# A change to a kernel

A Trainium2 kernel in raw Bass. Each change is traced through the code before it is run; then its result is given, and at the end why.

## The inputs

From the reference program:

~~~python
D_MODEL = 2048
BATCH = 1
SEQ = 256
DEPTH = 1
DEC_BATCH = 1
DEC_SEQ = 256
PAST_LEN = 128
RET_HEADS = 8
RET_DK = 128
RET_DV = 128
RET_QK = RET_HEADS * RET_DK
RET_WIDTH = RET_HEADS * RET_DV
CHUNK = 128
DIFF_HEADS = 8
DIFF_DQK = 64
DIFF_DV = 128
DIFF_QK = DIFF_HEADS * 2 * DIFF_DQK
DIFF_WIDTH = DIFF_HEADS * DIFF_DV
Q_BLOCK = 128
MIX_WIDTH = RET_WIDTH + DIFF_WIDTH
P_IN = 2 * RET_QK + 2 * RET_WIDTH + 2 * DIFF_QK + DIFF_WIDTH
PEER_HEADS = 8
PEER_NKEYS = 128
PEER_N = PEER_NKEYS * PEER_NKEYS
PEER_QDIM = 256
PEER_TOPK = 16
TOKEN_BLOCK = 128
EPS = 1e-6
kernel_name = "hybrid_retention_diffattn_peer_encoder"
_drawn_inputs = setup_inputs
def setup_inputs(seed: int = 0) -> dict:
    key = jax.random.key(seed)
    ks = jax.random.split(key, 32)
    f32 = jnp.float32
    nrm = lambda k, shape, s: jax.random.normal(k, shape, f32) * s
    base_logit = jnp.log(2.0 ** (5.0 + jnp.arange(RET_HEADS, dtype=f32)) - 1.0)
    return {
        "x_prompt": nrm(ks[0], (BATCH, SEQ, D_MODEL), 1.0),
        "x_sample": nrm(ks[1], (DEC_BATCH, DEC_SEQ, D_MODEL), 1.0),
        "c_prompt": nrm(ks[2], (BATCH, D_MODEL), 1.0),
        "c_sample": nrm(ks[3], (DEC_BATCH, D_MODEL), 1.0),
        "ada_w": nrm(ks[4], (DEPTH, D_MODEL, 6 * D_MODEL), 0.5 * D_MODEL ** -0.5),
        "ada_b": nrm(ks[5], (DEPTH, 6 * D_MODEL), 0.02),
        "mix_pre_w": 1.0 + nrm(ks[6], (DEPTH, D_MODEL), 0.02),
        "mix_post_w": 1.0 + nrm(ks[7], (DEPTH, D_MODEL), 0.02),
        "ffn_pre_w": 1.0 + nrm(ks[8], (DEPTH, D_MODEL), 0.02),
        "ffn_post_w": 1.0 + nrm(ks[9], (DEPTH, D_MODEL), 0.02),
        "w_in": nrm(ks[10], (DEPTH, D_MODEL, P_IN), D_MODEL ** -0.5),
        "w_out": nrm(ks[11], (DEPTH, MIX_WIDTH, D_MODEL), MIX_WIDTH ** -0.5),
        "ret_decay_fwd": base_logit[None] + nrm(ks[12], (DEPTH, RET_HEADS), 0.1),
        "ret_decay_bwd": base_logit[None] + nrm(ks[13], (DEPTH, RET_HEADS), 0.1),
        "ret_gn_w": 1.0 + nrm(ks[14], (DEPTH, RET_WIDTH), 0.02),
        "diff_lambda_q1": nrm(ks[15], (DEPTH, DIFF_DQK), 0.1),
        "diff_lambda_k1": nrm(ks[16], (DEPTH, DIFF_DQK), 0.1),
        "diff_lambda_q2": nrm(ks[17], (DEPTH, DIFF_DQK), 0.1),
        "diff_lambda_k2": nrm(ks[18], (DEPTH, DIFF_DQK), 0.1),
        "diff_subln_w": 1.0 + nrm(ks[19], (DEPTH, DIFF_DV), 0.02),
        "peer_w_query": nrm(ks[20], (DEPTH, D_MODEL, PEER_HEADS * PEER_QDIM), D_MODEL ** -0.5),
        "peer_sub_keys": nrm(ks[21], (DEPTH, PEER_HEADS, 2, PEER_NKEYS, PEER_QDIM // 2), (PEER_QDIM // 2) ** -0.5),
        "peer_u": nrm(ks[22], (DEPTH, PEER_N, D_MODEL), D_MODEL ** -0.5),
        "peer_v": nrm(ks[23], (DEPTH, PEER_N, D_MODEL), D_MODEL ** -0.5),
    }
def setup_inputs(seed=0):
    import zlib
    import numpy as np
    out = dict(_drawn_inputs(seed))
    spreads = {}
    factors = {'ffn_post_w': 8.0, 'ret_gn_w': 2.908}
    for name, (base, spread) in spreads.items():
        noise = np.random.default_rng([zlib.crc32(name.encode()), seed]).standard_normal(out[name].shape)
        drawn = base * np.exp(spread * noise) if base else spread * noise
        out[name] = __import__('jax').numpy.asarray(drawn.astype(out[name].dtype))
    for name, factor in factors.items():
        out[name] = (out[name] * factor).astype(out[name].dtype)
    return out
~~~

## The kernel

This version passes the check below. Parts that the changes do not touch are left out, as marked.

~~~python
import math
import numpy as np
P = 128
D = 2048
KD = D // P
SEQ = 256
GROUPS = 2
TPG = SEQ // P
NT = GROUPS * TPG
T = NT * P
HEADS = 8
DQK = 64
# ... lines 13 to 21 stand in the diff
LAM_INIT = 0.8 - 0.6 * math.exp(-0.3 * 0)
PEER_HEADS = 8
NKEYS = 128
TOPK = 16
SLOTS = PEER_HEADS * TOPK
WOC = 256
RSQRT_MAGIC = 0x5F3759DF
LOWEST = -3.0e38
XT = 32
# ... lines 31 to 40 left out
XSLOTS = SLOTS // XG
# ... lines 42 to 72 left out
def build_program(nc, x, ct, c_rows, ada_w, ada_wt, ada_b, rows, w_t, w_v, w_o, w_q, keys_t, decay, lams, post1, pre2, post2,
# ... lines 74 to 78 left out
    ALU, ACT, AX = mybir.AluOpType, mybir.ActivationFunctionType, mybir.AxisListType.X
    ds = bass.ds
    with ExitStack() as ctx:
# ... lines 82 to 91 left out
        def placed(name, at, shape, dtype=f32):
            return nc.alloc_sbuf_tensor_at("sb_" + name, shape, dtype, offset=base + 4 * at)
# ... lines 94 to 96 left out
        tops = sbuf("tops", [P, PIECE])
        ident = sbuf("ident", [P, P])
# ... lines 99 to 104 left out
        w_high = rounded("w_high", W0 + 2 * WT, [P, 2, WT])
        w_low = rounded("w_low", W0 + 4 * WT, [P, 2, WT])
        mix_out_sb = big_w[:, 6 * WT:6 * WT + 2 * T].rearrange("p (w t) -> p w t", w=2)
        o_sb = big_h[:, :].rearrange("p (t d) -> p t d", t=NT)
# ... lines 109 to 111 left out
            def take(n):
                at[0] += n
                assert at[0] <= arena.shape[1], at[0]
                return arena[:, at[0] - n:at[0]]
            return take
        take = carver(small)
        k_t, q_t, dk_t, dq_t = (take(T) for _ in range(4))
        vd = take(NT * 2 * P).rearrange("p (t m c) -> p t m c", t=NT, m=2)
        e_g = take(NT * P).rearrange("p (t c) -> p t c", t=NT)
        gate = take(NT * P).rearrange("p (t c) -> p t c", t=NT)
# ... lines 122 to 125 left out
        soft = take(4 * 512).rearrange("p (u m k) -> p u m k", u=4, m=2)
        attn = take(4 * SEQ).rearrange("p (u k) -> p u k", u=4)
        attn_t = take(4 * SEQ).rearrange("p (u s q) -> p u s q", u=4, s=TPG)
        alibi = take(2 * SEQ).rearrange("p (t k) -> p t k", t=TPG)
# ... lines 130 to 137 left out
        col_ring = big_x[:, GROUPS * D:GROUPS * D + 4 * PIECE].rearrange("p (r d) -> p r d", r=4)
# ... lines 139 to 141 left out
        post1_sb, pre2_sb = (small[:, i * D:(i + 1) * D] for i in (1, 2))
# ... lines 143 to 161 left out
        g_ring = placed("g_ring", at, [P, 2, NSTAGE, 2 * STAGE])
        gelu_sb = placed("gelu_sb", at + 4 * ND, [P, 2, ND])
        take = carver(placed("route_a", at, [P, D // 2]))
        top_if = take(2 * NT * TOPK).rearrange("p (m t k) -> p m t k", m=2, t=NT)
# ... lines 166 to 171 stand in the diff
        gates_a = take(SLOTS)
# ... lines 173 to 176 left out
        SM = sum(sizes)
# ... lines 178 to 184 left out
        take = carver(placed("route_b", at, [P, 7 * D // 2]))
# ... lines 186 to 211 left out
        take = carver(tiny)
        ss_x = take(8)
        rstd_x = take(8)
        nt_a, nt_b, nt_y = take(8), take(8), take(8)
# ... lines 216 to 222 left out
        bn6 = take(NT * 6).rearrange("p (t s) -> p t s", t=NT)
        mv = take(NT * 2).rearrange("p (t s) -> p t s", t=NT)
        nmax = take(4 * 2).rearrange("p (u m) -> p u m", u=4)
# ... lines 226 to 229 left out
        ss_out = take(4)
# ... lines 231 to 251 stand in the diff
            h2_hi h2_lo g_fin bs_t bs_ev g_hot g_mm g_ev g_out0 g_out1 g_quarter0 g_quarter1 g_quarter2 g_quarter3
# ... lines 253 to 255 left out
        S = {n: semaphore("s_" + n) for n in names}
        block = ctx.enter_context(nc.Block())
        def wait(eng, name, value):
            if not isinstance(value, int) or value > 0:
                eng.wait_ge(S[name], value)
        def wait_alone(eng, name, value):
            wait(eng, name, value)
            eng.sem_inc(S["spare"], 1)
# ... lines 264 to 268 left out
        def _(sp):
# ... lines 270 to 287 left out
            sp.dma_start(silu_d.rearrange("g (k p) -> (g k) p", p=P), silu_r).then_inc(S["silu_out"], 16)
# ... lines 289 to 296 left out
            sp.wait_ge(S["silu_out"], 16)
            for g in range(GROUPS):
                sp.dma_start(cols_in[g * 2 * KD:(g + 1) * 2 * KD, :],
                             mod_d[g, 0:2 * D].rearrange("(r c) -> r c", c=P)).then_inc(S["cols_in"], 16)
            def piece_load(h, n):
                wait(sp, "w_low", 8 * h + n - 1)
                if n < 4:
                    sp.dma_start(w_raw[:, n % 2, :], w_t[ds(h, 1), n].rearrange("a p k c -> p (a k c)")).then_inc(S[f"w_in{n % 2}"], 16)
                else:
                    sp.dma_start(w_raw[:, n % 2, 0:WV], w_v[ds(h, 1), n - 4].rearrange("a p k c -> p (a k c)"))\
                        .then_inc(S[f"w_in{n % 2}"], 16)
# ... lines 308 to 314 stand in the diff
                for w in range(2):
                    sp.dma_start(mix_d[w, ds(a, 1)].rearrange("a p t -> p (a t)"), mix_out_sb[:, w, :]).then_inc(S["mix_out"], 16)
            def head_loads(h, first=False, second=False, last=False):
                for n in range(8):
                    if n == 0 and not first:
                        wait(sp, "dif_sd", 4 * (h - 1))
                        sp.dma_start(alibi, alibi_c[ds(h - 1, 1)].rearrange("a p t k -> p (a t) k")).then_inc(S["alibi_in"], 16)
# ... lines 322 to 324 left out
                        piece_load(h + 1, n - 6)
# ... lines 326 to 332 stand in the diff
            sp.wait_ge(S["lg_rdy"], 1)
            sp.dma_start(dist, dist_c).then_inc(S["rows_in"], 16)
            sp.wait_ge(S["xtr"], KD)
            for g in range(GROUPS):
                sp.dma_start(silu_b[:, g, :], silu_d[g:g + 1, :].partition_broadcast(P)).then_inc(S["silu_in"], 16)
            sp.wait_ge(S["silu_in"], 32)
# ... lines 339 to 343 left out
            sp.wait_ge(S["dif_sd"], 4 * (HEADS - 1))
            sp.dma_start(alibi, alibi_c[HEADS - 1]).then_inc(S["alibi_in"], 16)
            mix_store(HEADS - 2)
            def wo_load(b, half):
                wait(sp, "w_low", 8 * HEADS + 2 * b + half - 1)
                sp.dma_start(w_raw[:, half, :], w_o[ds(b, 1), half].rearrange("a p k n -> p (a k n)")).then_inc(S[f"w_in{half}"], 16)
            for half in range(2):
                wo_load(0, half)
            sp.wait_ge(S["proj"], 8 * HEADS)
# ... lines 353 to 355 left out
            def mix_load(heads):
                sp.wait_ge(S["mix_out"], 32 * heads.stop)
                for w in range(2):
                    sp.dma_start(mix_t[:, w * HEADS + heads.start:w * HEADS + heads.stop, :], mix_d[w, heads].rearrange("a p t -> p a t"))\
                        .then_inc(S["mix_in"], 16)
# ... lines 361 to 383 stand in the diff
            for t in range(NT):
# ... lines 385 to 404 left out
            for a in range(XG):
                sp.dma_start(h2x[a * XT:(a + 1) * XT, :], o_sb[P - XT:P, NT - 1, :]).then_inc(S["h2x_in"], 16)
# ... lines 407 to 410 left out
            sp.wait_ge(S["h2x_in"], 16 * XG)
# ... lines 412 to 420 stand in the diff
                    sp.dma_start(g_d[n], stage[n % 2][:, :, :].rearrange("p i c -> p (i c)")).then_inc(S[f"g_out{n % 2}"], 16)
# ... lines 422 to 439 left out
            for a in range(XG):
                part, cols_ = slice(a * XT, (a + 1) * XT), slice(a * XSLOTS, (a + 1) * XSLOTS)
# ... lines 442 to 477 left out
        def _(pe):
# ... lines 479 to 509 left out
            def project(h, n):
                wait(pe, "w_low", 8 * h + n + 1)
                r = n % 2
                if n < 4:
                    wait(pe, "gate", 4 * (h - 1) + n + 1)
# ... lines 515 to 518 left out
                else:
                    for t in range(NT):
                        if n == 4:
                            wait(pe, "proj_ev", 8 * h + t + 1)
                        for kk in range(KD // 4):
                            k = (n - 4) * KD // 4 + kk
# ... lines 525 to 531 stand in the diff
                for s in range(TPG):
# ... lines 533 to 535 left out
            def dif_scores(a, u):
                g, m = groups_of(u)
                wait(pe, "proj_ev", 8 * a + 4)
# ... lines 539 to 547 left out
            def ret_values(a, g):
                wait(pe, "dif_sd", 4 * a + g + 1)
                wait(pe, "ret_pd", 2 * a + g + 1)
                wait(pe, "proj_ev", 8 * a + 6 + 2 * g)
# ... lines 552 to 555 left out
                last.then_inc(S["ret_v"], 1)
            def dif_transposes(a, u):
                wait(pe, "dif_c", 4 * a + u + 1)
                if u < 2:
                    wait(pe, "dif_sd", 4 * a + u + 3)
                else:
                    wait(pe, "dif_te", 4 * a + u - 1)
                for s in range(TPG):
                    last = nc.tensor.transpose(bank(4 + u % 2)[:, s * P:(s + 1) * P], attn[:, u, s * P:(s + 1) * P], ident[:, :])
                last.then_inc(S["dif_t"], 1)
            def dif_values(a, u):
# ... lines 567 to 573 stand in the diff
                    last = mm(bank(6 + u % 2)[:, 0:P], attn_t[:, u, s, :], vd[:, g * TPG + s, 1, :],
                              start=s == 0, stop=s == TPG - 1)
                last.then_inc(S["dif_v"], 1)
# ... lines 577 to 583 stand in the diff
                for t in range(NT):
                    last = nc.tensor.transpose(bank(4 + w)[:, t * P:(t + 1) * P], src[:, t, :], ident[:, :])
                last.then_inc(S["out_t"], 1)
            def head_step(h, a):
# ... lines 588 to 590 left out
                def step(f, *units):
                    if a is not None:
                        for u in units:
                            f(a, u)
# ... lines 595 to 617 left out
            def wo_block(b, r):
                for half in range(2):
                    wait(pe, "w_low", 8 * HEADS + 2 * b + half + 1)
                    for t in range(NT):
                        for kk in range(KD // 2):
                            k, c, toks = half * KD // 2 + kk, slice(kk * WOC, (kk + 1) * WOC), slice(t * P, (t + 1) * P)
                            last = split_products(bank(4 * r + t)[:, 0:WOC], ((mix_hi[:, k, toks], mix_lo[:, k, toks]),
                                                                              (w_high[:, half, c], w_low[:, half, c])),
                                                  k == 0, k == KD - 1)
                        if half:
                            last.then_inc(S["wo_mm"], 1)
                    if not half:
# ... lines 630 to 636 stand in the diff
            wo_block(1, 1)
            with pe.Fori(1, D // WOC // 2) as i:
                for r in range(2):
                    wait(pe, "wo_dve" if r else "wo_act", NT * i)
                    wo_block(2 * i + r, r)
            pe.wait_ge(S["wo_act"], NT * D // WOC // 2)
# ... lines 643 to 661 left out
            def key_scores(hd):
                for m in range(2):
                    wait(pe, "q_ev", 2 * hd + m + 1)
                    wait(pe, "sc_dve", 2 * (hd - 2) + m + 1)
# ... lines 666 to 671 left out
            for hd in range(PEER_HEADS):
# ... lines 673 to 678 stand in the diff
                acc = bank(r[1])[:, 0:ND]
# ... lines 680 to 682 left out
                if i < 2 * KD:
                    kk, part = i // 2, h2_lo if i % 2 else h2_hi
# ... lines 685 to 772 left out
        def _(act):
            acti = nc.scalar.activation
# ... lines 775 to 778 left out
            acti(lg_t[0], lg_t[0], ACT.Exp, scale=-1.0).then_inc(S["lg_e"], 1)
            act.wait_ge(S["lam_e"], 1)
            acti(lam_dot[:, 0:2], lam_dot[:, 0:2], ACT.Exp).then_inc(S["lam_e"], 1)
            for t in range(NT):
                act.wait_ge(S["x_in"], 16 * NT)
                wait(act, "sumsq", t)
                acti(psum[:, 4 * NB:8 * NB], x_sb[:, t, :], ACT.Square, accum_out=ss_x[:, t:t + 1]).then_inc(S["sumsq"], 1)
            act.wait_ge(S["colsT"], 1)
            acti(cols[:, 0:SUB + 1], bank(3)[:, 0:SUB + 1], ACT.Copy).then_inc(S["cols_ev"], 1)
            act.wait_ge(S["a1_cols"], 1)
            for k in range(KD):
                act.wait_ge(S["h_tmp"], k + 1)
                acti(h_hi[:, k, :], h_tmp[:, k % 2, :], ACT.Copy).then_inc(S["h_high"], 1)
            def split_high(h, n):
                wait(act, f"w_in{n % 2}", 16 * (4 * h + n // 2 + 1))
                wait(act, "proj", 8 * h + n - 1)
                w = WT if n < 4 else WV
                acti(w_high[:, n % 2, 0:w], w_raw[:, n % 2, 0:w], ACT.Copy).then_inc(S["w_high"], 1)
            def decay_exp(a):
                act.wait_ge(S["dlog"], a + 1)
# ... lines 799 to 805 stand in the diff
                    acti(dst, bank(n), ACT.Copy, scale=P ** -0.5 if n == 0 else 1.0).then_inc(S["proj_ev"], 1)
                else:
                    t = n - 4
                    g = t // TPG
                    wait(act, "ret_v", 2 * (h - 1) + g + 1)
                    wait(act, "dif_v", 4 * (h - 1) + 2 * g + 2)
                    wait(act, "gate", 4 * (h - 1) + t + 1)
                    v = bank(t)[:, 0:3 * P].rearrange("p (m c) -> p m c", m=3)
                    acti(vd[:, t, :, :], v[:, 0:3:2, :], ACT.Copy)
                    acti(e_g[:, t, :], v[:, 1, :], ACT.Exp, scale=-1.0).then_inc(S["proj_ev"], 1)
# ... lines 816 to 822 stand in the diff
                wait(act, "dif_t", 4 * a + u + 1)
                wait(act, "dif_v", 4 * (a - 1) + u + 1)
                acti(attn_t[:, u, :, :], bank(4 + u % 2)[:, 0:SEQ].rearrange("p (s q) -> p s q", s=TPG), ACT.Copy)\
# ... lines 826 to 830 left out
            def out_evacuate(a, w):
                if not (isinstance(a, int) and a == 0):
                    wait_alone(act, "mix_out", 32 * a)
                wait_alone(act, "out_t", 2 * a + w + 1)
                scale = sub_w if w else cols[:, ds(GN + a, 1)]
                acti(mix_out_sb[:, w, :], bank(4 + w), ACT.Copy, scale=scale).then_inc(S["out_te"], 1)
            def head_step(h, a, last=False):
# ... lines 838 to 848 left out
                def step(f, *units):
                    if a is not None:
                        for u in units:
                            f(a, u)
# ... lines 853 to 999 left out
            for t in range(NT):
# ... lines 1001 to 1004 left out
                acti(gather_ring[:, 2, :], y, ACT.Square, accum_out=ss_out[:, t:t + 1]).then_inc(S["sq_done"], 1)
        @block.vector
        def _(dve):
            vec = nc.vector
            chain = [0]
            def link(ins):
                chain[0] += 1
                ins.then_inc(S["dve"], 1)
                dve.wait_ge(S["dve"], chain[0])
# ... lines 1014 to 1022 left out
# ... lines 1023 to 1033 stand in the diff
            vec.tensor_tensor(silu_c, silu_c, silu_e, ALU.mult).then_inc(S["silu"], 1)
            dve.wait_ge(S["silu_e"], 2)
            link(vec.tensor_scalar(silu_re, silu_re, 1.0, None, ALU.add))
            link(vec.reciprocal(silu_re, silu_re))
            vec.tensor_tensor(silu_r, silu_r, silu_re, ALU.mult).then_inc(S["silu_rows"], 1)
# ... lines 1039 to 1054 left out
            for n in range(2):
                last = vec.tensor_tensor_reduce(out=lam_in[:, 2 * n, :], in0=lam_in[:, 2 * n, :], in1=lam_in[:, 2 * n + 1, :],
                                                scale=1.0, scalar=0.0, op0=ALU.mult, op1=ALU.add, accum_out=lam_dot[:, n:n + 1])
# ... lines 1058 to 1097 left out
            def decay_logs(a, link):
                wait(dve, "dtab", a)
                dve.sem_inc(S["spare"], 1)
                link(vec.tensor_copy(lg_h, lg_all[:, ds(2 * a, 2)]))
                link(vec.tensor_scalar(decay_log, dist[:, 1, :], lg_h[:, 1:2], None, ALU.mult))
                vec.scalar_tensor_tensor(decay_log, dist[:, 0, :], lg_h[:, 0:1], decay_log, ALU.mult, ALU.add).then_inc(S["dlog"], 1)
            def ret_decay(a, g, link):
                wait(dve, "ret_s", 2 * a + g + 1)
                wait(dve, "dtab", a + 1)
                wait(dve, "ret_v", 2 * (a - 1) + g + 1)
# ... lines 1108 to 1111 left out
            def dif_soft(a, u, link):
                g, m = groups_of(u)
                units = slice(g * TPG, (g + 1) * TPG)
# ... lines 1115 to 1125 stand in the diff
                link(vec.reciprocal(coef[:, u, :], esum[:, u, :]))
                vec.tensor_scalar(coef[:, u, 1:2], coef[:, u, 1:2], lam[:, 0:1], None, ALU.mult)
# ... lines 1128 to 1151 stand in the diff
                link(vec.tensor_scalar(nt_a[:, 0:2], dif_ss[:, 2 * pair:2 * pair + 2], 1.0 / P, EPS, ALU.mult, ALU.add))
                rsqrt(link, nt_y[:, 4:6], nt_a[:, 0:2], nt_y[:, 0:2], nt_b[:, 0:2])
                for j in range(2):
                    vec.tensor_scalar(diff_o[:, 2 * pair + j, :], bank(6 + j)[:, 0:P], nt_y[:, 4 + j:5 + j], None, ALU.mult)\
# ... lines 1156 to 1180 stand in the diff
                        for u in units:
                            f(a, u, link)
                def late(*pieces):
                    if h is not None:
                        late_pieces(h, pieces)
                def gates_of(*tiles):
                    if h is not None:
                        for t in tiles:
# ... lines 1189 to 1207 stand in the diff
                    decay_logs(h, link)
            def plain(ins, alone=False):
                link(ins)
# ... lines 1211 to 1217 stand in the diff
                c.done()
            chain[0] += (HEADS - 2) * PER_HEAD
            dve.sem_inc(S["late_cols"], 1)
# ... lines 1221 to 1227 stand in the diff
                    dve.wait_ge(S["mix_hi"], 2 * n + w + 1)
                    vec.tensor_tensor(mix_lo[:, ks, :], mix_t[:, ks, :], mix_hi[:, ks, :].bitcast(f32), ALU.subtract)\
                        .then_inc(S["mix_lo"], 1)
# ... lines 1231 to 1242 stand in the diff
            link(vec.tensor_scalar(nt_a[:, 0:NT], ss_x[:, 0:NT], 1.0 / D, EPS, ALU.mult, ALU.add))
            rsqrt(link, rstd_x[:, 0:NT], nt_a[:, 0:NT], nt_y[:, 0:NT], nt_b[:, 0:NT])
            for g in range(GROUPS):
                gate1_sb, scale2_sb, shift2_sb = coefs[g]
                dve.wait_ge(S["coef"], 2 * GROUPS)
                if g:
                    dve.wait_ge(S["shift2_in"], 16)
                for tt in range(TPG):
# ... lines 1251 to 1253 left out
                    vec.tensor_tensor(x_sb[:, t, :], x_sb[:, t, :], o_sb[:, t, :], ALU.add).then_inc(S["x1"], 1)
# ... lines 1255 to 1281 left out
            def route_head(hd):
                r = hd % 2
                wait(dve, "dec", hd - 1)
                for m in range(2):
                    b = bank(2 + m + 4 * r)
                    wait(dve, "sc_mm", 2 * hd + m + 1)
                    top16(lambda t: b[:, t * P:(t + 1) * P], lambda t: masked[:, t, 0:NKEYS], top_v[:, m], top_i[:, r, m], link)\
                        .then_inc(S["sc_dve"], 1)
                wait(dve, "sc_dve", 2 * hd + 2)
# ... lines 1291 to 1298 left out
            for hd in range(PEER_HEADS):
                route_head(hd)
                if hd == 0:
# ... lines 1302 to 1307 stand in the diff
            dve.wait_ge(S["route"], PEER_HEADS)
            by_head, by_head_e = (a.rearrange("p t (h k) -> p (t h) k", k=TOPK) for a in (gates, gates_e))
            heads_all = [P, NT * PEER_HEADS, TOPK]
            vec.tensor_tensor(by_head_e, by_head, by_head[:, :, 0:1].to_broadcast(heads_all), ALU.subtract).then_inc(S["gl_in"], 1)
# ... lines 1312 to 1431 left out
        def _(pool):
# ... lines 1433 to 1444 left out
            def link(ins):
                steps[0] += 1
                ins.then_inc(S["pool"], 1)
                pool.wait_ge(S["pool"], steps[0])
            for hd in range(PEER_HEADS):
# ... lines 1450 to 1461 left out
                pool.sem_inc(S["dec"], 1)
# ... lines 1463 to 1475 left out
def constants():
    s = np.arange(P)[:, None]
    rel = np.arange(384)[None, :] - P - s
    dist = np.stack([np.maximum(rel, 0), np.maximum(-rel, 0)], 1).astype(np.float32)
# ... lines 1480 to 1486 stand in the diff
    w_in = i["w_in"][0].reshape(KD, P, 7, HEADS, P)
    rq, rk, rv, rg, dq, dk, dv = (w_in[:, :, n] for n in range(7))
    def blocks(w, n):
        return w.reshape(KD, P, w.shape[1] // n, n).transpose(2, 1, 0, 3)
    a = {
        "x": np.concatenate([i["x_prompt"][0], i["x_sample"][0]], 0),
# ... lines 1493 to 1499 stand in the diff
        "w_v": np.stack([rv, rg, dv], 3).transpose(2, 0, 1, 3, 4).reshape(HEADS, 4, 4, P, 3 * P).transpose(0, 1, 3, 2, 4),
        "w_o": blocks(i["w_out"][0], WOC).reshape(D // WOC, P, 2, KD // 2, WOC).transpose(0, 2, 1, 3, 4),
        "w_q": blocks(i["peer_w_query"][0], P).reshape(PEER_HEADS, 2, P, KD, P),
        "keys_t": i["peer_sub_keys"][0].transpose(3, 0, 1, 2).reshape(P, -1),
# ... lines 1504 to 1511 left out
def kernel(**inputs):
# ... lines 1513 to 1523 left out
    mod_d = nc.dram_tensor("mod_scratch", (GROUPS, MODS * D), mybir.dt.float32).ap()
    silu_d = nc.dram_tensor("silu_scratch", (GROUPS, D), mybir.dt.float32).ap()
# ... lines 1526 to 1531 left out
~~~

## The check

Each version is built for the chip and then run in the instruction-level simulator with its race detector on. The run must end, and the outputs must be finite and agree with the reference within bounds. A version can fail by a data race, a semaphore race, a deadlock, NaN or inf, wrong values, a read of memory that it has not written, or a refusal by the build. The simulator fills memory that was never written with NaN and refuses most reads of bytes that still belong to an earlier tile.

## Change 1, to the kernel above

~~~diff
--- before.py
+++ after.py
@@ -13,9 +13,11 @@
 MODS = 6
 NB = 512
 ADA_BLOCKS = 2 * D // NB
-LATE = (MODS - 2) * KD
+LATE = 3 * KD
+HEAD_COLS = LATE // 8
 PIECE = D // 2
-PIECES = 2 * LATE // 8
+PIECES = 2 * HEAD_COLS
+LAST_PIECES = 2 * KD
 WT = KD * P
 WV = KD // 4 * 3 * P
 EPS = 1e-6
@@ -166,6 +168,7 @@
         part_f = take(2 * NT * TOPK).rearrange("p (m t k) -> p m t k", m=2, t=NT)
         eidx_last = take(SLOTS).bitcast(u32)
         pair_id = take(2 * SLOTS).rearrange("p (t s) -> p t s", t=2)
+        gate2_bias, gate2_rows = take(P)[0:GROUPS * KD, :], take(P)[0:GROUPS * KD, :]
         at += 6 * ND
         take = carver(placed("kept", at, [P, 512]))
         eidx_a = take(SLOTS).bitcast(u32)
@@ -231,21 +234,24 @@
         dif_ss = take(4)
         sub_w = take(1)
         late_all = take(SLOTS)
-        mod_cols = late_all.rearrange("p (g c) -> p g c", g=GROUPS)
-        mod_part = take(4 * 8).rearrange("p (s g c) -> p s g c", s=2, g=GROUPS)
+        mod_cols = late_all[:, 0:GROUPS * LATE].rearrange("p (g c) -> p g c", g=GROUPS)
+        gate2_cols = late_all[:, GROUPS * LATE:SLOTS].rearrange("p (g c) -> p g c", g=GROUPS)
+        mod_part = take(4 * KD).rearrange("p (s g c) -> p s g c", s=2, g=GROUPS)
         h_tmp = ret_out[:, :].rearrange("p (r t) -> p r t", r=2)
         take = carver(ret_out)
         ret_o = take(NT * P).rearrange("p (t c) -> p t c", t=NT)
         diff_o = take(NT * P).rearrange("p (t c) -> p t c", t=NT)
         products = tops[:, :]
-        mod_bias, mod_late = tops[:, 0:P], tops[:, P:2 * P]
+        mod_bias, mod_late = tops[0:GROUPS * LATE, 0:P], tops[0:GROUPS * LATE, P:2 * P]
+        silu_w = [placed(f"silu_w{g}", a, [P, D])[:, :] for g, a in enumerate((SM, SM + 5 * D))]
+        col_ring_w = placed("col_ring_w", SM + D, [P, 2, PIECE])
         psum = ctx.enter_context(nc.psum_tensor("ps_all", [P, 8 * NB], f32))
         def bank(i):
             return psum[:, i * NB:(i + 1) * NB]
         names = """consts rows_in x_in cols_in sumsq silu_e silu colsT cols_ev a1_cols lg_e lam_e lg_rdy
-            silu_rows silu_out silu_in col_in0 col_in1 col_in2 col_in3 col_a col_used late_cols late_t late_row late_out bias_in
+            silu_rows silu_out silu_in col_in0 col_in1 col_in2 col_in3 col_a col_used late_cols late_t late_row late_out bias_in silu_w gate2_cols gate2_t gate2_bias gate2_row gate2_out
             ada_in0 ada_in1 ada_mm ada_row mod_out0 mod_out1 xs xtr h_tmp h_high h_low
-            w_in0 w_in1 w_high w_low mix_out mix_in alibi_in proj proj_ev gate
+            w_in0 w_in1 w_high w_low mix_out mix_in alibi_in proj proj_v proj_ev gate
             dlog dtab ret_s ret_pd ret_v ret_n dif_s dif_sd dif_m dif_e dif_c dif_t dif_te dif_v dif_sq dif_n out_t out_te
             mix_hi mix_lo wo_half wo_mm wo_act wo_dve coef_in gate1_in shift2_in coef o_sq x1 x1_sq h2 h2tr h2tr_ev
             wq_a wq_b wq_in0 wq_in1 wq_in2 wq_in3 key_in q_mm q_ev sc_mm sc_dve route dec gl_in gl_exp
@@ -308,7 +314,7 @@
             def col_load(h, n):
                 if not (isinstance(h, int) and h == 0 and n < 4):
                     wait(sp, "col_used", h * PIECES + n - 3)
-                sp.dma_start(col_ring[:, n % 4, :], ada_wt[ds(h, 1), n // 2, :, n % 2, :].rearrange("a p k -> p (a k)"))\
+                sp.dma_start(col_ring[:, n % 4, :], ada_wt[ds(h * HEAD_COLS + n // 2, 1), :, n % 2, :].rearrange("a p k -> p (a k)"))\
                     .then_inc(S[f"col_in{n % 4}"], 16)
             def mix_store(a):
                 sp.wait_ge(S["out_te"], 2 * a + 2)
@@ -326,7 +332,8 @@
                     if n == 1 and not first and not second:
                         mix_store(h - 2)
                     for c in range(2):
-                        col_load(h, 2 * n + c)
+                        if 2 * n + c < PIECES:
+                            col_load(h, 2 * n + c)
             for n in range(2):
                 piece_load(0, n)
             sp.wait_ge(S["cols_ev"], 1)
@@ -361,23 +368,32 @@
             mix_load(slice(0, HEADS - 1))
             sp.wait_ge(S["col_used"], HEADS * PIECES)
             for g in range(GROUPS):
-                sp.dma_start(mod_bias[g * LATE:(g + 1) * LATE, :], ada_b[0, 2 * D:MODS * D].rearrange("(c p) -> c p", p=P))\
+                sp.dma_start(mod_bias[g * LATE:(g + 1) * LATE, :], ada_b[0, 2 * D:5 * D].rearrange("(c p) -> c p", p=P))\
                     .then_inc(S["bias_in"], 16)
             mix_store(HEADS - 1)
             mix_load(slice(HEADS - 1, HEADS))
             sp.wait_ge(S["late_row"], 1)
             for g in range(GROUPS):
-                sp.dma_start(mod_d[g, 2 * D:MODS * D].rearrange("(c p) -> c p", p=P), mod_late[g * LATE:(g + 1) * LATE, :])\
+                sp.dma_start(mod_d[g, 2 * D:5 * D].rearrange("(c p) -> c p", p=P), mod_late[g * LATE:(g + 1) * LATE, :])\
                     .then_inc(S["late_out"], 16)
             sp.wait_ge(S["late_out"], 32)
             sp.wait_ge(S["out_te"], 2 * HEADS)
-            sp.dma_start(post1_sb, post1.partition_broadcast(P)).then_inc(S["coef_in"], 16)
+            for g in range(GROUPS):
+                sp.dma_start(silu_w[g], silu_d[g:g + 1, :].partition_broadcast(P)).then_inc(S["silu_w"], 16)
+            def last_col_load(n):
+                wait(sp, "col_used", HEADS * PIECES + n - 1)
+                sp.dma_start(col_ring_w[:, n % 2, :], ada_wt[LATE + n // 2, :, n % 2, :]).then_inc(S[f"col_in{n % 2}"], 16)
+            for n in range(2):
+                last_col_load(n)
             sp.dma_start(pre2_sb, pre2.partition_broadcast(P)).then_inc(S["coef_in"], 16)
             for g, n in ((1, 0), (1, 1), (0, 2)):
                 coef_load(g, n).then_inc(S["coef_in"], 16)
-            with sp.Fori(1, D // WOC) as b:
-                for half in range(2):
-                    wo_load(b, half)
+            for n in range(2, 2 * (D // WOC)):
+                wo_load(n // 2, n % 2)
+                for c in range(2 * n - 2, 2 * n if n < 2 * (D // WOC) - 1 else LAST_PIECES):
+                    last_col_load(c)
+            sp.wait_ge(S["col_used"], HEADS * PIECES + LAST_PIECES)
+            sp.dma_start(post1_sb, post1.partition_broadcast(P)).then_inc(S["coef_in"], 16)
             sp.wait_ge(S["wo_mm"], D // WOC * NT)
             for n in range(2):
                 coef_load(0, n).then_inc(S["gate1_in"], 16)
@@ -412,9 +428,18 @@
             query_load(5)
             for k in range(RAW):
                 unit_load(k)
+            for g in range(GROUPS):
+                sp.dma_start(gate2_bias[g * KD:(g + 1) * KD, :], ada_b[0, 5 * D:MODS * D].rearrange("(c p) -> c p", p=P))\
+                    .then_inc(S["gate2_bias"], 16)
             for n in range(6, 2 * PEER_HEADS):
                 sp.wait_ge(S["q_mm"], n - 3)
                 query_load(n)
+                if n == 9:
+                    sp.wait_ge(S["gate2_row"], 1)
+                    for g in range(GROUPS):
+                        sp.dma_start(mod_d[g, 5 * D:MODS * D].rearrange("(c p) -> c p", p=P), gate2_rows[g * KD:(g + 1) * KD, :])\
+                            .then_inc(S["gate2_out"], 16)
+            sp.wait_ge(S["gate2_out"], 16 * GROUPS)
             def stage_store(n):
                 sp.wait_ge(S["g_ev"], PER_STAGE * (n + 1))
                 if n < NSTAGE - 1:
@@ -525,7 +550,13 @@
                             c, toks = slice(kk * 3 * P, (kk + 1) * 3 * P), slice(t * P, (t + 1) * P)
                             last = split_products(bank(t)[:, 0:3 * P], ((h_hi[:, k, toks], h_lo[:, k, toks]),
                                                                         (w_high[:, r, c], w_low[:, r, c])), k == 0, k == KD - 1)
-                last.then_inc(S["proj"], 1)
+                        if n == 7:
+                            last.then_inc(S["proj_v"], 1)
+                if n < 7:
+                    last.then_inc(S["proj"], 1)
+                else:
+                    wait(pe, "proj_v", NT * h + NT)
+                    pe.sem_inc(S["proj"], 1)
             def ret_scores(a, g):
                 wait(pe, "proj_ev", 8 * a + 2)
                 wait(pe, "out_te", 2 * (a - 1) + g + 1)
@@ -567,7 +598,7 @@
                 g, qt = groups_of(u)
                 wait(pe, "dif_te", 4 * a + u + 1)
                 if u < 2:
-                    wait(pe, "ret_n", 2 * a + u + 1)
+                    wait(pe, "ret_n", a + 1)
                 else:
                     wait(pe, "dif_n", 4 * a + u - 1)
                 for s in range(TPG):
@@ -577,7 +608,7 @@
             def out_transposes(a, w):
                 wait(pe, "dif_te", 4 * a + 3 + w)
                 if w == 0:
-                    wait(pe, "ret_n", 2 * a + 2)
+                    wait(pe, "ret_n", a + 1)
                 else:
                     wait(pe, "dif_n", 4 * a + 4)
                 src = diff_o if w else ret_o
@@ -630,7 +661,7 @@
                         last.then_inc(S["wo_half"], 1)
             pe.wait_ge(S["out_te"], 2 * HEADS)
             pe.wait_ge(S["late_cols"], 1)
-            nc.tensor.transpose(bank(7)[:, 0:P], late_all, ident[:, :]).then_inc(S["late_t"], 1)
+            nc.tensor.transpose(bank(7)[0:GROUPS * LATE, 0:P], late_all[:, 0:GROUPS * LATE], ident[:, :]).then_inc(S["late_t"], 1)
             pe.wait_ge(S["mix_lo"], 4)
             wo_block(0, 0)
             pe.wait_ge(S["late_row"], 1)
@@ -673,6 +704,10 @@
                 query(hd, 0)
                 if hd:
                     key_scores(hd - 1)
+                if hd == 1:
+                    pe.wait_ge(S["gate2_cols"], 1)
+                    nc.tensor.transpose(bank(4)[0:GROUPS * KD, 0:P], late_all[:, GROUPS * LATE:SLOTS], ident[:, :])\
+                        .then_inc(S["gate2_t"], 1)
                 query(hd, 1)
             key_scores(PEER_HEADS - 1)
             def up_product(k, b, i, place, r):
@@ -799,7 +834,10 @@
                 wait(act, "ret_pd", 2 * a)
                 acti(decay_tab, decay_log, ACT.Exp).then_inc(S["dtab"], 1)
             def evacuate(h, n):
-                wait(act, "proj", 8 * h + min(n + 1, 4) if n < 4 else 8 * h + 8)
+                if n < 4:
+                    wait(act, "proj", 8 * h + n + 1)
+                else:
+                    wait(act, "proj_v", NT * h + n - 3)
                 if n < 4:
                     wait(act, "ret_s" if n < 2 else "dif_s", 2 * h if n < 2 else 4 * h)
                     dst = (k_t, q_t, dk_t, dq_t)[n]
@@ -816,7 +854,7 @@
             def soft_exp(a, u):
                 wait(act, "dif_m", 4 * a + u // TPG * TPG + 2)
                 for m in range(2):
-                    last = acti(soft[:, u, m, :], soft[:, u, m, :], ACT.Exp, scale=DQK ** -0.5, bias=nmax[:, u, m:m + 1],
+                    last = acti(soft[:, u, m, :], soft[:, u, m, :], ACT.Exp, bias=nmax[:, u, m:m + 1],
                                 accum_out=esum[:, u, m:m + 1])
                 last.then_inc(S["dif_e"], 1)
             def attn_evacuate(a, u):
@@ -1023,11 +1061,11 @@
             def rsqrt(link, out_, v, y, a):
                 link(vec.tensor_scalar(a.bitcast(i32), v.bitcast(i32), 1, None, ALU.logical_shift_right))
                 link(vec.tensor_scalar(y.bitcast(i32), a.bitcast(i32), -1.0, float(RSQRT_MAGIC), ALU.mult, ALU.add))
-                for n in range(4):
+                for n in range(3):
                     link(vec.scalar_tensor_tensor(a, y, -0.5, y, ALU.mult, ALU.mult))
-                    link(vec.tensor_tensor(a, a, v, ALU.mult))
-                    link(vec.scalar_tensor_tensor(out_ if n == 3 else y, a, 1.5, y, ALU.add, ALU.mult))
-            RSQRT = 14
+                    link(vec.scalar_tensor_tensor(a, a, 1.0, v, ALU.mult, ALU.mult))
+                    link(vec.scalar_tensor_tensor(out_ if n == 2 else y, a, 1.5, y, ALU.add, ALU.mult))
+            RSQRT = 11
             dve.wait_ge(S["silu_e"], 1)
             link(vec.tensor_scalar(silu_e, silu_e, 1.0, None, ALU.add))
             link(vec.reciprocal(silu_e, silu_e))
@@ -1115,11 +1153,10 @@
                 wait(dve, "alibi_in", 16 * (a + 1))
                 wait(dve, "dif_s", 4 * a + u + 1)
                 b = bank(6 + u if u < 2 else 2 + u)
-                vec.tensor_tensor(soft[:, units, m, :], b.rearrange("p (t k) -> p t k", t=TPG), alibi, ALU.add)\
-                    .then_inc(S["dif_sd"], 1)
+                vec.scalar_tensor_tensor(soft[:, units, m, :], b.rearrange("p (t k) -> p t k", t=TPG), DQK ** -0.5, alibi,
+                                         ALU.mult, ALU.add).then_inc(S["dif_sd"], 1)
                 wait(dve, "dif_sd", 4 * a + u + 1)
-                link(vec.tensor_reduce(nmax[:, units, m], soft[:, units, m, :], axis=AX, op=ALU.max, negate=True))
-                vec.tensor_scalar(nmax[:, units, m], nmax[:, units, m], DQK ** -0.5, None, ALU.mult).then_inc(S["dif_m"], 1)
+                vec.tensor_reduce(nmax[:, units, m], soft[:, units, m, :], axis=AX, op=ALU.max, negate=True).then_inc(S["dif_m"], 1)
             def dif_combine(a, u, link):
                 wait(dve, "dif_e", 4 * a + u + 1)
                 wait(dve, "dif_t", 4 * (a - 1) + u + 1)
@@ -1128,24 +1165,23 @@
                 link(vec.tensor_scalar(attn[:, u, :], soft[:, u, 0, :], coef[:, u, 0:1], None, ALU.mult))
                 vec.scalar_tensor_tensor(attn[:, u, :], soft[:, u, 1, :], coef[:, u, 1:2], attn[:, u, :], ALU.mult, ALU.add)\
                     .then_inc(S["dif_c"], 1)
-            def ret_norm(a, g, link):
-                wait(dve, "ret_v", 2 * a + g + 1)
+            def ret_norm(a, link):
+                wait(dve, "ret_v", 2 * a + GROUPS)
                 wait(dve, "out_t", 2 * a)
-                for tt in range(TPG):
-                    last = vec.bn_stats(bn6[:, g * TPG + tt, :], bank(6 + g)[:, tt * P:(tt + 1) * P])
+                for t in range(NT):
+                    last = vec.bn_stats(bn6[:, t, :], bank(6 + t // TPG)[:, t % TPG * P:(t % TPG + 1) * P])
                 link(last, alone=True)
-                for tt in range(TPG):
-                    last = vec.bn_aggr(mv[:, g * TPG + tt, :], bn6[:, g * TPG + tt, :])
+                for t in range(NT):
+                    last = vec.bn_aggr(mv[:, t, :], bn6[:, t, :])
                 link(last)
-                link(vec.tensor_scalar(nt_a[:, 0:TPG], mv[:, g * TPG:(g + 1) * TPG, 1], EPS, None, ALU.add))
-                rsqrt(link, nt_y[:, 4:4 + TPG], nt_a[:, 0:TPG], nt_y[:, 0:TPG], nt_b[:, 0:TPG])
-                for tt in range(TPG):
-                    t = g * TPG + tt
-                    last = vec.tensor_scalar(ret_o[:, t, :], bank(6 + g)[:, tt * P:(tt + 1) * P], mv[:, t, 0:1],
-                                             nt_y[:, 4 + tt:5 + tt], ALU.subtract, ALU.mult)
+                link(vec.tensor_scalar(nt_a[:, 0:NT], mv[:, :, 1], EPS, None, ALU.add))
+                rsqrt(link, nt_y[:, 4:4 + NT], nt_a[:, 0:NT], nt_y[:, 0:NT], nt_b[:, 0:NT])
+                for t in range(NT):
+                    last = vec.tensor_scalar(ret_o[:, t, :], bank(6 + t // TPG)[:, t % TPG * P:(t % TPG + 1) * P], mv[:, t, 0:1],
+                                             nt_y[:, 4 + t:5 + t], ALU.subtract, ALU.mult)
                 link(last)
-                vec.tensor_tensor(ret_o[:, g * TPG:(g + 1) * TPG, :], ret_o[:, g * TPG:(g + 1) * TPG, :],
-                                  gate[:, g * TPG:(g + 1) * TPG, :], ALU.mult).then_inc(S["ret_n"], 1)
+                vec.scalar_tensor_tensor(ret_o.rearrange("p t c -> p (t c)"), ret_o.rearrange("p t c -> p (t c)"), 1.0,
+                                         gate.rearrange("p t c -> p (t c)"), ALU.mult, ALU.mult).then_inc(S["ret_n"], 1)
             def dif_norm(a, pair, link):
                 wait(dve, "dif_sq", 4 * a + 2 * pair + 2)
                 wait(dve, "out_t", 2 * a)
@@ -1156,25 +1192,27 @@
                         .then_inc(S["dif_n"], 1)
             def silu_gate(h, t, link):
                 wait(dve, "proj_ev", 8 * h + 5 + t)
-                link(vec.tensor_scalar(e_g[:, t, :], e_g[:, t, :], 1.0, None, ALU.add))
+                link(vec.scalar_tensor_tensor(e_g[:, t, :], e_g[:, t, :], 1.0, e_g[:, t, :], ALU.add, ALU.max))
                 link(vec.reciprocal(e_g[:, t, :], e_g[:, t, :]))
                 vec.tensor_tensor(gate[:, t, :], e_g[:, t, :], bank(t)[:, P:2 * P], ALU.mult).then_inc(S["gate"], 1)
+            def late_piece(n, w, silu, place, part, used):
+                half, c = n % 2, n // 2
+                wait(dve, f"col_in{place}", part)
+                wait(dve, "col_used", used)
+                vec.tensor_tensor_reduce(out=products, in0=w, in1=silu[0], scale=1.0, scalar=0.0, op0=ALU.mult, op1=ALU.add,
+                                         accum_out=mod_part[:, half, 0, c:c + 1]).then_inc(S["col_a"], 1)
+                wait(dve, "col_a", used + 1)
+                vec.tensor_tensor_reduce(out=w, in0=w, in1=silu[1], scale=1.0, scalar=0.0, op0=ALU.mult, op1=ALU.add,
+                                         accum_out=mod_part[:, half, 1, c:c + 1]).then_inc(S["col_used"], 1)
             def late_pieces(h, pieces):
                 for n in pieces:
-                    c, half, place = n // 2, n % 2, n % 4
-                    w = col_ring[:, place, :]
+                    half, place = n % 2, n % 4
                     silu = [silu_b[:, g, half * PIECE:(half + 1) * PIECE] for g in range(GROUPS)]
-                    wait(dve, f"col_in{place}", 16 * (h * (PIECES // 4) + n // 4 + 1))
-                    wait(dve, "col_used", h * PIECES + n)
-                    vec.tensor_tensor_reduce(out=products, in0=w, in1=silu[0], scale=1.0, scalar=0.0, op0=ALU.mult, op1=ALU.add,
-                                             accum_out=mod_part[:, half, 0, c:c + 1]).then_inc(S["col_a"], 1)
-                    wait(dve, "col_a", h * PIECES + n + 1)
-                    vec.tensor_tensor_reduce(out=w, in0=w, in1=silu[1], scale=1.0, scalar=0.0, op0=ALU.mult, op1=ALU.add,
-                                             accum_out=mod_part[:, half, 1, c:c + 1]).then_inc(S["col_used"], 1)
+                    late_piece(n, col_ring[:, place, :], silu, place, 16 * (h * (PIECES // 4) + n // 4 + 1), h * PIECES + n)
             def late_sums(h, link):
                 wait(dve, "col_used", (h + 1) * PIECES)
                 dve.sem_inc(S["spare"], 1)
-                link(vec.tensor_tensor(mod_cols[:, :, ds(h * 8, 8)], mod_part[:, 0, :, :], mod_part[:, 1, :, :], ALU.add))
+                link(vec.tensor_tensor(mod_cols[:, :, ds(h * HEAD_COLS, HEAD_COLS)], mod_part[:, 0, :, 0:HEAD_COLS], mod_part[:, 1, :, 0:HEAD_COLS], ALU.add))
             def head_step(h, a, link):
                 def step(f, *units):
                     if a is not None:
@@ -1189,19 +1227,19 @@
                             silu_gate(h, t, link)
                 step(ret_decay, 0, 1)
                 step(dif_soft, 0, 1)
-                late(0, 1, 2)
+                late(0, 1)
                 step(dif_soft, 2, 3)
-                late(3, 4, 5)
+                late(2, 3)
                 step(dif_combine, 0, 1)
-                late(6)
-                step(ret_norm, 0, 1)
-                late(7, 8, 9)
+                if a is not None:
+                    ret_norm(a, link)
+                late(4, 5, 6)
                 step(dif_combine, 2, 3)
+                late(7, 8)
+                step(dif_norm, 0)
+                late(9)
+                step(dif_norm, 1)
                 late(10, 11)
-                step(dif_norm, 0)
-                late(12, 13)
-                step(dif_norm, 1)
-                late(14, 15)
                 gates_of(0, 1, 2, 3)
                 if h is not None:
                     late_sums(h, link)
@@ -1211,7 +1249,7 @@
             dve.wait_ge(S["rows_in"], 48)
             head_step(0, None, plain)
             head_step(1, 0, plain)
-            PER_HEAD = 1 + 4 + 8 + 2 * (3 + RSQRT + 1) + 2 * (1 + RSQRT) + 8 + 2
+            PER_HEAD = 1 + 8 + (3 + RSQRT + 1) + 2 * (1 + RSQRT) + 8 + 2
             with dve.Fori(2, HEADS) as h:
                 c = Chain(chain[0] - 2 * PER_HEAD, h, PER_HEAD)
                 head_step(h, h - 1, c)
@@ -1221,7 +1259,7 @@
             head_step(None, HEADS - 1, plain)
             dve.wait_ge(S["late_t"], 1)
             dve.wait_ge(S["bias_in"], 32)
-            vec.tensor_tensor(mod_late, bank(7)[:, 0:P], mod_bias, ALU.add).then_inc(S["late_row"], 1)
+            vec.tensor_tensor(mod_late, bank(7)[0:GROUPS * LATE, 0:P], mod_bias, ALU.add).then_inc(S["late_row"], 1)
             for n, heads in enumerate((slice(0, HEADS - 1), slice(HEADS - 1, HEADS))):
                 for w in range(2):
                     ks = slice(w * HEADS + heads.start, w * HEADS + heads.stop)
@@ -1231,12 +1269,20 @@
             def coef_products(g):
                 vec.tensor_tensor(coefs[g][0], coefs[g][0], post1_sb, ALU.mult).then_inc(S["coef"], 1)
                 vec.scalar_tensor_tensor(coefs[g][1], coefs[g][1], 1.0, pre2_sb, ALU.add, ALU.mult).then_inc(S["coef"], 1)
+            dve.wait_ge(S["silu_w"], 16 * GROUPS)
+            dve.wait_ge(S["late_out"], 16 * GROUPS)
+            for i in range(D // WOC // 2):
+                for n in range(i * LAST_PIECES // 4, (i + 1) * LAST_PIECES // 4):
+                    half = n % 2
+                    late_piece(n, col_ring_w[:, half, :], [silu_w[g][:, half * PIECE:(half + 1) * PIECE] for g in range(GROUPS)],
+                               half, 16 * (HEADS * PIECES // 4 + n // 2 + 1), HEADS * PIECES + n)
+                for t in range(NT):
+                    wait(dve, "wo_mm", (2 * i + 1) * NT + t + 1)
+                    vec.tensor_copy(o_sb[:, t, (2 * i + 1) * WOC:(2 * i + 2) * WOC], bank(4 + t)[:, 0:WOC]).then_inc(S["wo_dve"], 1)
+            dve.wait_ge(S["col_used"], HEADS * PIECES + LAST_PIECES)
+            vec.tensor_tensor(gate2_cols, mod_part[:, 0], mod_part[:, 1], ALU.add).then_inc(S["gate2_cols"], 1)
             dve.wait_ge(S["coef_in"], 16 * 5)
             coef_products(1)
-            with dve.Fori(0, D // WOC // 2) as i:
-                for t in range(NT):
-                    wait_alone(dve, "wo_mm", (2 * i + 1) * NT + t + 1)
-                    vec.tensor_copy(o_sb[:, t, ds((2 * i + 1) * WOC, WOC)], bank(4 + t)[:, 0:WOC]).then_inc(S["wo_dve"], 1)
             dve.wait_ge(S["gate1_in"], 32)
             coef_products(0)
             dve.wait_ge(S["o_sq"], NT)
@@ -1302,6 +1348,10 @@
                     dve.wait_ge(S["h2_hi"], 1)
                     vec.tensor_tensor(h2_lo[:, :, :], h2_t[:, :, D0:D0 + ND], h2_hi[:, :, :].bitcast(f32), ALU.subtract)\
                         .then_inc(S["h2_lo"], 1)
+                if hd == 1:
+                    dve.wait_ge(S["gate2_t"], 1)
+                    dve.wait_ge(S["gate2_bias"], 16 * GROUPS)
+                    vec.tensor_tensor(gate2_rows, bank(4)[0:GROUPS * KD, 0:P], gate2_bias, ALU.add).then_inc(S["gate2_row"], 1)
                 if hd == 5:
                     unit_low(0)
                     unit_low(1)
@@ -1480,7 +1530,7 @@
     slopes = 2.0 ** (-8.0 * np.arange(1, HEADS + 1) / HEADS)
     q = np.arange(SEQ).reshape(TPG, P).T
     away = np.abs(q[:, :, None] - np.arange(SEQ)[None, None, :])
-    alibi = (-slopes[:, None, None, None] * DQK ** 0.5 * away[None]).astype(np.float32)
+    alibi = (-slopes[:, None, None, None] * away[None]).astype(np.float32)
     return {"ident": np.eye(P, dtype=np.float32), "dist": dist, "alibi": alibi,
             "iota": np.tile(np.arange(NKEYS, dtype=np.float32), (P, 1))}
 def lay_out(i):
@@ -1493,7 +1543,7 @@
         "ct": np.concatenate([i["c_prompt"], i["c_sample"]], 0).reshape(GROUPS, KD, P).transpose(2, 1, 0).reshape(P, -1),
         "c_rows": np.concatenate([i["c_prompt"], i["c_sample"]], 0).reshape(GROUPS * KD, P),
         "ada_w": blocks(i["ada_w"][0][:, 0:2 * D], NB),
-        "ada_wt": i["ada_w"][0][:, 2 * D:].T.reshape(HEADS, 8, P, 2, PIECE),
+        "ada_wt": i["ada_w"][0][:, 2 * D:].T.reshape(LATE + KD, P, 2, PIECE),
         "ada_b": i["ada_b"],
         "rows": np.concatenate([i["mix_pre_w"][0].reshape(KD, P), i["ret_gn_w"][0].reshape(HEADS, P), i["diff_subln_w"]], 0),
         "w_t": np.stack([rk, rq, dk, dq], 0).transpose(3, 0, 2, 1, 4),
~~~

### Trace

1. Hunks in order.
 - Constants: `LATE` 64→48, `HEAD_COLS` 6, `PIECES` 16→12, `LAST_PIECES` 32.
 - `route_a`: `gate2_bias`, `gate2_rows`.
 - `tiny`: `late_all` split 96 + 32, `mod_part` 32→64 floats. Placed `silu_w0/1`, `col_ring_w`. New semaphores, `proj_v` among them.
 - SP: `col_load` index, `if 2 * n + c < PIECES`, bias and late stores cut to 5D, 32 last column loads interleaved with `wo_load`, `post1_sb` moved later, gate2 bias load and store.
 - PE: `proj_v` per token tile, `ret_n` waits at a+1, 96-row transpose into bank 7, 32-row transpose into bank 4.
 - ACT: `evacuate` waits on `proj_v`; `soft_exp` loses its scale.
 - DVE: three-round `rsqrt`, fused `dif_soft`, one `ret_norm`, fused gate, `late_piece`, `PER_HEAD`, wo loop unrolled with last pieces, gate2 sums and rows.
 - Host: `alibi` without the root, `ada_wt` reshape.

2. Column layout. `ada_wt` has 4D = 8192 rows, so reshape(64, 128, 2, 1024) fits. Head h, piece n reads block 6h + n//2: head 0 reads 0..5, head 3 reads 18..23, head 7 reads 42..47. The last phase reads 48..63. `mod_cols` g=1 starts at column 48, and after the transpose row g*48+c goes to `mod_d[g, 2D:5D]`, 48 rows. `gate2_cols` is 2×16 at columns 96..127, row g*16+c. Indices agree.

3. Column semaphores. Twelve pieces over four places give 3 DMAs each per head, matching `PIECES // 4`. After eight heads `col_in0` is 16·24. Last piece n waits 16·(24 + n//2 + 1): n=0 gives 400, n=31 gives 640 on `col_in1`. Only places 0 and 1 increment. `last_col_load(n)` waits `col_used` 96+n-1, so piece n-2 is done. Two-slot reuse is ordered.

4. Do the last loads cover 0..31? SP issues 0,1; n=2 issues 2,3; n=8 issues 14,15; n=14 issues 26,27; n=15 gives range(28, 32). All once.

5. Can this loop deadlock? DVE i=0 needs column 7, issued at n=4 after `w_low` ≥ 67, the split of weight piece 2, whose slot needs PE past piece 0. PE `wo_block(0, 0)` waits `mix_lo` 4, which DVE supplies before the loop. i=1 needs column 15, n=8, `w_low` ≥ 71: piece 6, after piece 4, block 2, which needs no DVE copy. i=2 needs column 23, n=12, `w_low` ≥ 75: piece 10 after piece 8 in block 4; block 3 before it needs `wo_dve` 4, given at i=0. i=3 needs column 31, n=15, `w_low` ≥ 78: piece 13 after piece 11, block 5, needing `wo_dve` 8, given at i=1. The cycle does not close. The lines that increment `w_low` are left out; the two-slot rule is taken from `w_raw[:, half, :]`.

6. Memory in that phase. `col_ring_w` spans SM+D..SM+2D, the bytes of `post1_sb` if `small` starts at SM. `post1_sb` is now loaded after `wait_ge(S["col_used"], HEADS * PIECES + LAST_PIECES)`, which closes that. `silu_w[0]` covers the first D floats, `k_t` to `dq_t`; SP has waited for `out_te` 16, so the head readers are finished. `products` overwrites `tops`, where `mod_late` lives; DVE first waits `late_out` 32. Both `silu_w` loads are waited at 32. The places of `coefs` fall in left-out lines; no printed line puts them on the bytes of `silu_w[1]` at SM+5D.

7. `coef_in` still gets five loads: pre2, three `coef_load`, post1. DVE waits 80 after its copies, and SP's post1 wait depends only on `col_used`, which DVE reaches earlier. No cycle.

8. `mod_part` writes: g=0 is signalled by `col_a`, waited before the g=1 reduce; the sum waits `col_used` 128. Every [2,2,16] entry is written by n=0..31. During heads only 0:6 is read. Tiny's capacity is left out.

9. `proj_v`. Only n==7 increments it, once per t, since `last` there ends k=15 of bank t. h=0: 1..4; h=3: 13..16; h=7: 29..32. ACT waits 4h+n-3, for n=4 4h+1. The Trainium skill on TensorE says matmuls complete in program order, and PE waits for `proj_v` 4h+4 before its sequencer `sem_inc` on `proj`, so `proj` is not raised early by a sequencer instruction. ACT reads bank 0 while PE writes bank 1: different banks, so the collision rule on the PSUM page is kept.

10. `ret_n`. One increment per head, waits a+1. `ret_norm` waits `ret_v` 2a+2, reads banks 6 and 7, and links its last norm before the gate multiply. `dif_values` u<2 overwrites banks 6, 7 only after `ret_n`. Could PE run `dif_values(a, 0)` before `ret_values(a, 1)`? The order in PE's `head_step` is left out. `ret_values` needs `dif_sd` and `ret_pd`, both earlier on DVE, and `proj_ev`, while `dif_values` needs transposes after `dif_c`; nothing printed forms the bad order.

11. DVE counts. `dif_soft` now has 0 links (four removed); `ret_norm` 3+11+1; `dif_norm` 2·(1+11); combine 2·4; gates 2·4; `late_sums` and `decay_logs` 1+2. `PER_HEAD` = 1+8+15+24+8+2 = 58, consistent. `rsqrt` has 2+9 = 11 links. Three Newton rounds from the magic seed reach fp32 rounding level. `nt_y[:, 4:8]` fits take(8), and `nt_y[:, 0:4]` does not overlap it.

12. Softmax. Old: exp(0.125·(s+8·b) − 0.125·max). New `soft` = 0.125·s+b, bias −max. Same values. The reduce waits on `dif_sd`. The STT has one PSUM input, which the PSUM page allows. The gate fusion max(e+1, e) = e+1.

13. Late pieces against SP. At n=4, column 9 waits for pieces 0..5; piece 5 now follows `ret_norm(a)`, and `piece_load(h, 7)` comes later on SP. So project(h,7) depends on `dif_combine(a, 0/1)` and `ret_norm(a)`. These need ACT exps of a and PE `ret_values(a)`. A cycle would arise only if PE or ACT placed those behind n=7 of h. Those orders are left out; `evacuate(h, 4)` already requires `ret_v` and `dif_v` of h−1, so `ret_values`, the transposes and values of a must be available around the end of the projections. Open, leaning closed.

14. gate2 in routing. `route_a` use: 128+128+128+256+256 = 896 ≤ 1024. PE transposes into bank 4 at hd 1; scores of head 0 and 1 use banks 2,3 and 6,7. The banks of `query` are left out; a query in bank 4 would collide. DVE adds after `gate2_t` and `gate2_bias`. SP at n==9 waits `gate2_row`, which needs `key_scores(1)`, run after query(2,0), load n=4, already issued. No deadlock. `gate2_out` is waited before `stage_store`, so the `mod_d` read and `g_ring` reuse issued later by SP are ordered.

15. Small operands: transpose of [128, 96] into 96 partitions and [128, 32] into 32 start at partition 0; DVE adds read one PSUM input each. Legal.

16. Weighing: no printed line gives a certain fault. The remaining exposure is the bank of `query` (B), the head interleave of step 13 (D), and tiny capacity (H). The riskiest new access is the last-column ring over `post1_sb`, closed by the wait on `col_used` 128. The forecast is a pass.

Verdict before the run: it passes the check (chance of passing: 70 in 100).

### Result

The version passed the check. It also gave the right result on a Trainium2 chip.

## Why change 1 passed

A near version deadlocked:

~~~text
DeadlockException: Deadlock detected!
simulate(): machine quiescent with 45 timeline(s) still parked — deadlock:
  core 0 I-11498: parked on SemWait { wait: SyncWait { sync_type: semaphore, id: 145, ant_name: Some("s_w_in1"), wait_mode: sem_ge_reg, wait_value: None, wait_reg: Some("Activation_tmp_11441") }, receive_overhead_ns: 4 }
  core 0 I-14847: parked on SemWait { wait: SyncWait { sync_type: semaphore, id: 176, ant_name: Some("s_wo_mm"), wait_mode: sem_ge_imm, wait_value: Some(21), wait_reg: None }, receive_overhead_ns: 7 }
[cut]
~~~

From that version to this one:

~~~diff
--- before.py
+++ after.py
@@ -391,5 +391,5 @@
             for n in range(2, 2 * (D // WOC)):
                 wo_load(n // 2, n % 2)
-                for c in range(3 * n - 4, min(3 * n - 1, LAST_PIECES)):
+                for c in range(2 * n - 2, 2 * n if n < 2 * (D // WOC) - 1 else LAST_PIECES):
                     last_col_load(c)
             sp.wait_ge(S["col_used"], HEADS * PIECES + LAST_PIECES)
~~~

The place most easily broken is SP's last loop, where `last_col_load` waits for `col_used` ahead of the `wo_load` calls that the vector engine itself needs. Column 26 waits for `col_used` 121, so column piece 24 must be used. The vector engine reaches piece 24 at i=3, after its i=2 copies wait for `wo_mm` 21 to 24, all of output block 5. That block needs `wo_load(5, 1)`, issued at n=11.

`range(2 * n - 2, ...)` puts column 26 at n=14, after that load. Columns 10 and 18 come at n=6 and n=10; they need blocks 1 and 3, whose second halves load at n=3 and n=7.

The near version's `3 * n - 4` puts column 26 at n=10, after `wo_load(5, 0)` only. SP then waits for `col_used` 121 while the count stands at 120. The message shows a wait for `s_wo_mm` 21, and one on `s_w_in1` with an Activation register, likely the split waiting for block 5's second half. SP's own wait is in the cut part. The rule comes from the code: one queue issues in order, so a wait ahead of a load delays that load.

The trace in hindsight. The forecast was right. Step 5 came nearest. It followed the columns that each vector trip needs back through `w_low`, with correct numbers, and ended "The cycle does not close". It left out the opposite leg: SP's `col_used` waits holding back later `wo_load` calls. The tests missing were columns 10, 18 and 26. Step 16 then named the ring over `post1_sb` as the riskiest access, though the near run points to the load order. Steps 5, 6, 8, 10, 13 and 14 rested partly on left-out lines. The pass settles for this version in the simulator the order of head work in steps 10 and 13, the query banks of step 14 and the space of step 8; the chip run gave the right result too.

To carry over. When one queue interleaves two load streams and one stream's loads wait for a consumer, find the first load whose wait needs each consumer trip to have begun, and check that every other load which the previous trip needs is issued before it.
